# A change to a kernel

A Trainium2 kernel in raw Bass. Each change is traced through the code before it is run; then its result is given, and at the end why.

## The inputs

From the reference program:

~~~python
D_MODEL = 1024
BATCH = 1
SEQ = 512
DEPTH = 1
GRID_W = 64
Q_BLOCK = 128
ROPE_THETA = 10000.0
EPS = 1e-6
H_A = 8
QK_NOPE = 64
QK_ROPE = 32
V_DIM_A = 64
Q_LORA = 256
KV_LORA = 128
H_B = 8
KV_B = 2
HD_B = 64
D_FF = 4 * D_MODEL
PLE_DIM = 256
IN_SPLITS = [Q_LORA, KV_LORA + QK_ROPE, H_B * HD_B, KV_B * HD_B, KV_B * HD_B, D_MODEL, D_MODEL]
D_IN = sum(IN_SPLITS)
DEPTH_2 = 2
N_A_LAYERS = DEPTH_2 // 2
N_B_LAYERS = DEPTH_2 - N_A_LAYERS
GDN_HEADS = 8
GDN_DK = 128
GDN_DV = 128
GDN_QK_WIDTH = GDN_HEADS * GDN_DK
GDN_V_WIDTH = GDN_HEADS * GDN_DV
GDN_CONV = 4
GDN_CHUNK = 64
GDN_IN_WIDTH = 2 * GDN_QK_WIDTH + 2 * GDN_V_WIDTH + 2 * GDN_HEADS
FOX_HEADS = 16
FOX_HD = 64
FOX_WIDTH = FOX_HEADS * FOX_HD
FOX_QBLOCK = 128
KV_WIDTH = 2 * FOX_WIDTH + FOX_HEADS
D_FF_2 = int(math.ceil(8 * D_MODEL / 3 / 256) * 256)
RMS_EPS = 1e-6
_drawn_inputs = setup_inputs
def setup_inputs(seed=0):
    out = dict(first_inputs(seed))
    for name, value in second_inputs(seed + 1).items():
        if name != "x":
            out[name + "_2"] = value
    return out
def setup_inputs(seed=0):
    import zlib
    import numpy as np
    out = dict(_drawn_inputs(seed))
    spreads = {}
    factors = {'g_mix': 4.895, 'g_qa': 8.0, 'g_kva': 5.612, 'g_qn': 8.0, 'g_kn': 8.0, 'g_ple': 25.83}
    for name, (base, spread) in spreads.items():
        noise = np.random.default_rng([zlib.crc32(name.encode()), seed]).standard_normal(out[name].shape)
        drawn = base * np.exp(spread * noise) if base else spread * noise
        out[name] = __import__('jax').numpy.asarray(drawn.astype(out[name].dtype))
    for name, factor in factors.items():
        out[name] = (out[name] * factor).astype(out[name].dtype)
    return out
~~~

## The kernel

This version passes the check below. Parts that the changes do not touch are left out, as marked.

~~~python
import math
import numpy as np
P = 128
T = 512
TT = T // P
D = 1024
DT = D // P
EPS = 1e-6
GRID_W = 64
ROPE_THETA = 10000.0
HEADS = 8
NOPE, ROPE, DV_A = 64, 32, 64
# ... lines 13 to 23 left out
GDN_QKV = 3 * GH * P
FOX_HEADS, FOX_HD = 16, 64
D_FF2 = 2816
CHUNK = 2048
# ... lines 28 to 54 left out
        at, n = CONST_AT[name]
# ... lines 56 to 81 left out
class Chunk:
    def __init__(self, first, i=0, per_turn=0):
        assert per_turn % 2 == 0
        self.slot = first % 2
        self.number = first + i * per_turn if per_turn else first
        self.uses = first // 2 + 1 + i * (per_turn // 2) if per_turn else first // 2 + 1
        self.first, self.i, self.per_turn = first, i, per_turn
class Stage:
    def __init__(self, nc, label, place=None, at=None):
        from contextlib import ExitStack
        self.nc, self.label, self.stack, self.sems = nc, label, ExitStack(), []
        self.place, self.at = place, at
# ... lines 94 to 124 left out
        self.high = enter(nc.sbuf_tensor("weights_high", [P, 2, CHUNK], f32r))
        self.low = enter(nc.sbuf_tensor("weights_low", [P, 2, CHUNK], f32r))
        self.loaded = [enter(nc.semaphore(f"weights_loaded_{s}")) for s in range(2)]
        self.high_ready = enter(nc.semaphore("weights_high_ready"))
        self.low_ready = enter(nc.semaphore("weights_low_ready"))
        self.products = enter(nc.semaphore("products_done"))
# ... lines 131 to 137 left out
        self.width, self.tiles_before, tiles = [], [0], 0
# ... lines 139 to 160 left out
        at = names.index(name)
# ... lines 162 to 165 left out
    def split_high(self, act, chunk):
        if chunk.first >= self.total:
            return
        width = self.width[chunk.first]
        act.wait_ge(self.loaded[chunk.slot], 16 * chunk.uses)
        if chunk.first in self.apart:
            act.wait_ge(self.products, self.apart[chunk.first][2])
        elif chunk.first >= 2:
            act.wait_ge(self.products, self.tiles_at(chunk, -1))
        self.nc.scalar.copy(self.high_of(chunk.first)[:, 0:width],
                            self.raw[:, chunk.slot, 0:width]).then_inc(self.high_ready, 1)
    def tiles_at(self, chunk, by=0):
        at = self.tiles_before[chunk.first + by]
# ... lines 179 to 192 left out
    def split_low_vector(self, dve, n):
        if n >= self.total:
            return
        width = self.width[n]
        dve.wait_ge(self.high_ready, n + 1)
        self.nc.vector.tensor_tensor(out=self.low_of(n)[:, 0:width],
                                     in0=self.raw[:, n % 2, 0:width],
                                     in1=self.high_of(n)[:, 0:width].bitcast(self.f32),
                                     op=self.sub).then_inc(self.low_ready, 1)
    def split_low_all(self, pool, name):
        first = self.start[name] + 1
# ... lines 204 to 212 left out
    def parts(self, chunk, kt):
        width = self.width[chunk.first]
        return [x[:, 0:width].rearrange("p (k c) -> p k c", k=kt) for x in (self.high_of(chunk.first), self.low_of(chunk.first))]
# ... lines 216 to 220 left out
    def cols(matrix, kt, n, at, tiles=2):
# ... lines 222 to 229 left out
    def pairs(matrix, turns, start=0):
# ... lines 231 to 251 left out
        first = [GH * P + 256 * i for i in range(4)] + [256 * i for i in range(4)] + [2 * GH * P + 256 * i for i in range(4)]
        features = [cols(gdn, DT, 256, fixed(at)) for at in first]
        decay = cols(gdn, DT, 2 * GH, fixed(GDN_QKV + D), 1)
        gates = [halves(gdn, T, fixed(GDN_QKV + T * side), half) for side in range(2) for half in range(2)]
# ... lines 256 to 258 left out
        forget = cols(kv, DT, 256, fixed(2 * D + FOX_HEADS - 256), 1)
# ... lines 260 to 280 left out
def pack_weights(plan):
    chunks, shapes = [], []
    for name, segments in plan:
        shapes.append((name, [(turns, [(kt, cols, count) for kt, cols, _, count in items]) for turns, items in segments]))
        for turns, items in segments:
            for i in range(turns):
                for kt, cols, part, _ in items:
                    chunk = np.zeros((P, CHUNK), np.float32)
# ... lines 289 to 297 left out
    for name, tiles in GAIN_ROWS:
# ... lines 299 to 302 left out
def build_program(nc, w, plan, constants, tables, out):
# ... lines 304 to 311 left out
    def place(name, at, shape, dtype=mybir.dt.float32):
        under = int(at * 256)
        if under == 0:
            with nc.sbuf_tensor(name, shape, dtype) as tensor:
                return tensor
        with nc.sbuf_tensor(name + "_under", [P, under], mybir.dt.float32), nc.sbuf_tensor(name, shape, dtype) as tensor:
            return tensor
    def stage(label, at=None):
        return Stage(nc, label, place, at)
    with ctx:
        weights = Weights(nc, enter, plan, w["weights"])
        const = enter(nc.sbuf_tensor("const", [P, N_SMALL_CONST], f32))
        gains = enter(nc.sbuf_tensor("gains", [P, N_GAINS], f32))
        conv = enter(nc.sbuf_tensor("conv", [P, N_CONV], f32))
        x = enter(nc.sbuf_tensor("x_stream", [P, DT, T], f32))
        square_sum = enter(nc.sbuf_tensor("square_sum", [P, T], f32))
        psum = enter(nc.psum_tensor("psum", [P, 8, T], f32))
# ... lines 329 to 335 left out
        def product(bank, w_parts, a_parts, first, last):
            (wh, wl), (ah, al) = w_parts, a_parts
            nc.tensor.matmul(bank, wh, ah, start=first, stop=False)
            nc.tensor.matmul(bank, wh, al, start=False, stop=False)
            return nc.tensor.matmul(bank, wl, ah, start=False, stop=last)
        def product_by_parts(pe, k, banks, w_parts, x_parts, high_done, low_done):
# ... lines 342 to 344 left out
            for bank, sl in columns:
                nc.tensor.matmul(psum[:, bank, :], wh[:, k, sl], xh, start=k == 0, stop=False)
                nc.tensor.matmul(psum[:, bank, :], wl[:, k, sl], xh, start=False, stop=False)
            pe.wait_ge(low_done, k + 1)
            for bank, sl in columns:
                last = nc.tensor.matmul(psum[:, bank, :], wh[:, k, sl], xl, start=False, stop=k == DT - 1)
                if k == DT - 1:
                    last.then_inc(weights.products, 1)
# ... lines 353 to 359 stand in the diff
            k_pe, q_lat, kv_lat = place("k_pe", 118, [P, T]), place("q_lat", 120, [P, 2, T]), place("kv_lat", 124, [P, T])
            q_split, kv_split = place("q_split", 80, [P, 2, 2, T], f32r), place("kv_split", 126, [P, 2, T], f32r)
            table, squares, turned = place("table", 130, [P, 4, T]), place("row_squares_1", 138, [P, 2, T]), place("turned", 142, [P, 2, T])
            factor, latent_ring = place("factor_1", 146, [P, T]), place("latent_ring", 148, [P, 2, T])
            ring = [latent_ring[:, 0, :], latent_ring[:, 1, :], turned[:, 1, :]]
            values = q_lat[:, 0, :]
            q_rope = latent_ring
# ... lines 367 to 373 stand in the diff
            jobs += [(qk_b[:, n, :], turned[:, (n + 1) % 2, :], 2, HD_B ** -0.5 if n < 4 else 1.0) for n in range(6)]
# ... lines 375 to 378 left out
            with stage("front", 152) as s:
                entry = NextEntry(s, "mixer", lambda t: gain("g_mix", t), split, factor, 6, 7, squares)
# ... lines 381 to 383 left out
                freed, k_read, tanh_ready = s.sem("freed"), s.sem("k_read"), s.sem("tanh_ready")
# ... lines 385 to 388 left out
                head_squared, head_summed, head_mean, head_root, head_inverted, head_spread, normed = [s.sem("head_" + n) for n in (
# ... lines 390 to 396 stand in the diff
                def v_done(j):
                    return weights.tiles_before[latent_chunk + 1] + 2 * j + 2
                def gate_bank(g):
                    return {n_gates - 2: 7, n_gates - 1: 6}.get(g, (first_gate + g) % 4)
                def gate_done(g):
                    return weights.tiles_before[gate_chunk] + g + 1
                with nc.Block() as block:
# ... lines 404 to 417 left out
                    def _(pe):
# ... lines 419 to 492 left out
                        parts = weights.parts(Chunk(latent_chunk), 2)
# ... lines 494 to 500 left out
                        pe.wait_ge(freed, 10)
# ... lines 502 to 507 left out
                        parts = weights.parts(Chunk(latent_chunk + 1), 1)
                        latent = (kv_split[:, 0, :], kv_split[:, 1, :])
                        for j in range(TT):
                            if j >= 2:
                                pe.wait_ge(k_read, 2 * j - 2)
                            product(psum[:, 4 + j % 2, :], [y[:, 0, j * P:(j + 1) * P] for y in parts],
                                    latent, True, True).then_inc(weights.products, 1)
                            product(psum[:, free(first_v + j), :], [y[:, j * P:(j + 1) * P] for y in latent],
                                    [y[:, 0, HEADS * NOPE:] for y in parts], True, True).then_inc(weights.products, 1)
# ... lines 517 to 522 stand in the diff
                                pe.wait_ge(freed, first_gate + g - 1)
                                attn.first_scores(pe)
# ... lines 525 to 531 stand in the diff
                        weights.split_high(act, Chunk(c0))
                        act.wait_ge(gains_in, 16)
# ... lines 534 to 542 left out
                        for n in range(2):
                            act.wait_ge(freed, n + 1)
                            nc.scalar.activation(squares[:, n, :], q_lat[:, n, :], ACT.Square).then_inc(latent_squared, 1)
                        act.wait_ge(freed, 3)
# ... lines 547 to 551 left out
                        for n in range(3):
                            target = q_split[:, 0, n, :] if n < 2 else kv_split[:, 0, :]
                            act.wait_ge(latent_scaled, n + 1)
                            nc.scalar.copy(target, ring[n]).then_inc(latent_high, 1)
                        def head_square(n):
                            act.wait_ge(freed, 5 + n if n < 4 else 9)
# ... lines 558 to 561 left out
                            nc.scalar.activation(squares[:, n % 2, :], qk_b[:, n, :], ACT.Square).then_inc(head_squared, 1)
# ... lines 563 to 570 left out
                        for h in range(HEADS):
                            act.wait_ge(weights.products, k_done(h // 2))
                            nc.scalar.copy(k_a[0:NOPE, h, :], psum[(lower, upper)[h % 2], 4 + h // 2 % 2, :]).then_inc(k_read, 1)
# ... lines 574 to 578 left out
                        for g in range(n_gates):
                            if g == n_gates - 1:
# ... lines 581 to 587 stand in the diff
                    def _(pool):
                        pool.wait_ge(weights.products, weights.tiles_before[latent_chunk + 1])
                        pool.wait_ge(in_place, 1)
                        for h in range(HEADS):
                            nc.gpsimd.tensor_copy(k_a[NOPE:DQ_A, h, :], k_pe[NOPE:DQ_A, :]).then_inc(heads_filled, 1)
                        for h in range(HEADS):
# ... lines 594 to 601 left out
                    def _(dve):
                        def evict(m, target):
                            dve.wait_ge(weights.products, m + 1)
                            nc.vector.tensor_tensor(out=target, in0=psum[:, m % 4, :], in1=factor[:], op=ALU.mult).then_inc(freed, 1)
                        def low(c):
                            weights.split_low_vector(dve, c)
                        def rope_tile(n):
                            tile, buffer, at, scale = jobs[n]
                            if n >= n_a:
                                dve.wait_ge(normed, n - n_a + 1)
# ... lines 612 to 657 left out
                        for n in range(3):
                            parts = (q_split[:, 0, n, :], q_split[:, 1, n, :]) if n < 2 else (kv_split[:, 0, :], kv_split[:, 1, :])
# ... lines 660 to 688 left out
                        for j in range(TT):
                            dve.wait_ge(weights.products, v_done(j))
                            nc.vector.tensor_copy(v_a[:, j, :], psum[:, (first_v + j) % 4, :]).then_inc(freed, 1)
# ... lines 692 to 698 left out
                        for g in range(n_gates):
# ... lines 700 to 702 left out
                            nc.vector.tensor_tensor(out=gates[:, g, :], in0=psum[:, gate_bank(g), :], in1=factor[:],
                                                    op=ALU.mult).then_inc(freed, 1)
                            for n in rotations.get(g, ()):
                                rope_tile(n)
                            if g in spreads:
                                n = spreads[g]
                                dve.wait_ge(head_spread, n + 1)
# ... lines 710 to 724 stand in the diff
                self.small = place(label + "_small", at + 12, [P, 3, self.units])
                (self.scored, self.max_ready, self.exp_ready, self.inverted, self.normed, self.turned, self.turned_act, self.attended,
                 self.high_ready, self.stored) = [s.sem(f"{label}_{n}") for n in (
                    "scored", "max_ready", "exp_ready", "inverted", "normed", "turned", "turned_act", "attended", "high_ready", "stored")]
# ... lines 729 to 735 stand in the diff
                pair, qt = self.steps[step]
                n = self.keys(step)
                for head in range(2):
                    u = 2 * step + head
                    if u >= 4:
                        pe.wait_ge(self.max_ready if self.forget else self.exp_ready, u - 3)
                    query, key = pair.query(head, qt), pair.key(head, n)
# ... lines 743 to 752 left out
            def turn(self, pe, step):
                for u in (2 * step, 2 * step + 1):
                    pe.wait_ge(self.normed, u + 1)
# ... lines 756 to 758 left out
                        last = nc.tensor.transpose(psum[:, 4 + u % 2, kt * P:(kt + 1) * P],
                                                   self.prob_tiles[:, u % 6, kt * P:(kt + 1) * P], identity)
# ... lines 761 to 768 stand in the diff
                for kt in range(n):
                    for head in range(2):
                        last = nc.tensor.matmul(
                            psum[head * HD_B:(head + 1) * HD_B, self.result_bank(step), qt * P:(qt + 1) * P], pair.value(head, kt),
                            self.prob_t[:, (2 * step + head) % 6, kt * P:(kt + 1) * P], start=kt == 0, stop=kt == n - 1)
                last.then_inc(self.attended, 1)
            def first_scores(self, pe):
                if self.forget:
                    pe.wait_ge(self.causal.ready, self.causal.steps)
                self.score(pe, 0)
                self.score(pe, 1)
            def tensor(self, pe, result_bank_free=()):
                n = len(self.steps)
                for step in range(0, n, 2):
# ... lines 783 to 788 stand in the diff
                    if step >= 2:
                        self.attend(pe, step - 2)
                        self.attend(pe, step - 1)
                    self.turn(pe, step + 1)
            def last_results(self, pe):
                self.attend(pe, len(self.steps) - 2)
                self.attend(pe, len(self.steps) - 1)
            def wait_tile(self, pe, k):
                if k == 3:
                    self.last_results(pe)
                pe.wait_ge(self.stored, k + 1)
            def wait_bank(self, pe, bank):
                if bank < 4:
                    pe.wait_ge(self.max_ready if self.forget else self.exp_ready, self.units)
# ... lines 803 to 809 stand in the diff
                pair, n = self.steps[step][0], self.keys(step)
                for head in range(2):
                    u = 2 * step + head
                    dve.wait_ge(self.scored, u + 1)
                    if self.forget:
                        if u == 0:
                            pair.wait_decay(dve)
                        if u >= 4:
                            dve.wait_ge(self.exp_ready, u - 3)
                        nc.vector.tensor_tensor_reduce(
                            out=self.decayed[:, u % 4, 0:n], in0=psum[:, u % 4, 0:n], in1=pair.decay(head, n), scale=-1.0,
# ... lines 821 to 824 left out
            def store_low(self, dve, step):
# ... lines 826 to 833 stand in the diff
                nc.vector.reciprocal(self.small[:, 2, 2 * step:2 * step + 2],
# ... lines 835 to 837 left out
                for u in (2 * step, 2 * step + 1):
                    nc.vector.tensor_scalar(self.prob_tiles[:, u % 6, 0:n], self.prob_tiles[:, u % 6, 0:n], self.small[:, 2, u:u + 1], None,
                                            ALU.mult).then_inc(self.normed, 1)
# ... lines 841 to 845 left out
            def vector(self, dve):
                for step in range(0, len(self.steps), 2):
# ... lines 848 to 856 left out
                    else:
                        if step >= 2:
                            self.maximum(dve, step + 1)
# ... lines 860 to 865 stand in the diff
                    return
                n = self.keys(step)
                for u in (2 * step, 2 * step + 1):
# ... lines 869 to 871 left out
                    source = self.decayed[:, u % 4, 0:n] if self.forget else psum[:, u % 4, 0:n]
                    nc.scalar.activation(self.prob_tiles[:, u % 6, 0:n], source, ACT.Exp, bias=self.small[:, 0, u:u + 1],
                                         scale=-1.0 if self.forget else 1.0,
                                         accum_out=self.small[:, 1, u:u + 1]).then_inc(self.exp_ready, 1)
            def store_high(self, act, step):
# ... lines 877 to 883 stand in the diff
                    act.wait_ge(self.turned, u + 1)
                    if step >= 3:
                        act.wait_ge(self.attended, step - 2)
                    nc.scalar.copy(self.prob_t[:, u % 6, 0:n], psum[:, 4 + u % 2, 0:n]).then_inc(self.turned_act, 1)
# ... lines 888 to 890 left out
            def scalar(self, act):
                for step in range(0, len(self.steps), 2):
                    if not self.forget and step >= 2:
# ... lines 894 to 897 left out
                        self.store_high(act, step - 1)
# ... lines 899 to 904 stand in the diff
                self.n, self.q, self.k, self.v, self.out = n, q, k, v, n
            def query(self, head, qt):
                return self.q[0:DQ_A, 2 * self.n + head, qt * P:(qt + 1) * P]
            def key(self, head, n):
                return self.k[0:DQ_A, 2 * self.n + head, 0:n]
            def value(self, head, kt):
                at = (2 * self.n + head) * DV_A
                return self.v[:, kt, at:at + DV_A]
        class GroupedPair:
            def __init__(self, n, qk, v):
                self.n, self.qk, self.v, self.out = n, qk, v, HEADS // 2 + n
            def query(self, head, qt):
                return self.qk[head * HD_B:(head + 1) * HD_B, self.n, qt * P:(qt + 1) * P]
            def key(self, head, n):
                return self.qk[head * HD_B:(head + 1) * HD_B, HEADS // 2 + self.n // 2, 0:n]
            def value(self, head, kt):
                at = self.n // 2 * HD_B
                return self.v[:, kt, at:at + HD_B]
        class ForgetPair:
            def __init__(self, n, q, k, v, minus_c, minus_c_in):
                self.n, self.q, self.k, self.v, self.out = n, q, k, v, n
                self.minus_c, self.minus_c_in = minus_c, minus_c_in
# ... lines 927 to 937 left out
        def whole_tile(chunk, m, bank, split):
            high, low = weights.parts(Chunk(chunk), DT)
            sl = slice(m * P, (m + 1) * P)
# ... lines 941 to 944 left out
        class NextEntry:
            def __init__(self, s, prefix, gain_at, split, factor, sum_bank, spread_bank, squares=None, root=True):
                self.gain_at, self.split, self.factor, self.squares, self.root_taken = gain_at, split, factor, squares, root
                self.sum_bank, self.spread_bank = sum_bank, spread_bank
                self.stat = s.sbuf(prefix + "_entry_stat", [P, 4, TT], f32)
                (self.high_done, self.low_done, self.summed, self.mean, self.rooted, self.inverted, self.spread,
                 self.factor_ready) = [s.sem(f"{prefix}_entry_{n}") for n in (
                    "high_done", "low_done", "summed", "mean", "rooted", "inverted", "spread", "factor_ready")]
                if squares is not None:
                    self.squared, self.accumulated = s.sem(prefix + "_entry_squared"), s.sem(prefix + "_entry_accumulated")
# ... lines 955 to 961 left out
            def square(self, act, k):
                ring = self.squares.shape[1]
# ... lines 964 to 975 left out
            def first_chunks(self, pe, start, banks):
                lag = 1 if start + 1 in weights.apart else 4
                for i in range(DT + lag):
                    for c, k in ((0, i), (1, i - lag)):
# ... lines 980 to 988 left out
                        for m in range(2):
                            sl = slice(m * P, (m + 1) * P)
# ... lines 991 to 1022 left out
        class Merge:
            def __init__(self, s, attended, gates, merged, part):
                self.attended, self.gates, self.merged, self.part, self.start = attended, gates, merged, part, weights.start["merge"]
                self.product_read, self.summed, self.high_ready, self.low_done = [
                    s.sem(f"merge_{n}") for n in ("product_read", "summed", "high_ready", "low_done")]
            def sync(self, sp):
                weights.load_for(sp, "merge")
            def tensor(self, pe):
                for i in range(2):
                    for c in range(2):
                        chunk = self.start + 2 * i + c
                        pe.wait_ge(weights.low_ready, chunk + 1)
                        high, low = weights.parts(Chunk(chunk), 4)
                        for m in range(4):
                            if i == 1:
                                pe.wait_ge(self.product_read, 4 * c + m + 1)
                            sl = slice(m * P, (m + 1) * P)
# ... lines 1040 to 1046 stand in the diff
                for i in range(2):
                    weights.split_high(act, Chunk(self.start + 2 * i + 2))
                    for m in range(4):
                        act.wait_ge(self.summed, 4 * i + m + 1)
                        nc.scalar.activation(self.merged[:, 0, 4 * i + m, :], self.part[:, 0, m, :], ACT.Copy,
                                             scale=0.5).then_inc(self.high_ready, 1)
                    weights.split_high(act, Chunk(self.start + 2 * i + 3))
            def vector(self, dve):
                def gate(i, c, m):
                    chunk = self.start + 2 * i + c
                    dve.wait_ge(weights.products, weights.tiles_before[chunk] + m + 1)
# ... lines 1058 to 1061 left out
                def low(i, m):
                    dve.wait_ge(self.high_ready, 4 * i + m + 1)
# ... lines 1064 to 1080 left out
        class MixerOut:
            def __init__(self, s, merge, entry):
                self.merge, self.entry, self.start = merge, entry, weights.start["mixer_out"]
                self.added = s.sem("mixer_added")
            def sync(self, sp):
                weights.load_for(sp, "mixer_out")
            def tensor(self, pe):
                start, merged = self.start, self.merge.merged
# ... lines 1089 to 1123 left out
            def __init__(self, s, before, entry, following, embedding, hidden_high, hidden_low, rings):
                self.before, self.entry, self.following, self.embedding = before, entry, following, embedding
                self.hidden = (hidden_high, hidden_low)
                self.relu, self.square, self.scaled = [rings[:, at:at + 2, :] for at in (0, 2, 4)]
                self.start = weights.start["mlp"]
                self.rectified, self.squared, self.high_ready, self.hidden_ready, self.read, self.added = [s.sem(f"mlp_{n}") for n in (
                    "rectified", "squared", "high_ready", "hidden_ready", "read", "added")]
# ... lines 1131 to 1261 left out
            def __init__(self, s, p_tiles, p_split, kept):
                self.p_tiles, self.p_split, self.kept, self.start = p_tiles, p_split, kept, weights.start["ple"]
                self.p_in, self.high_ready, self.low_ready, self.read = [s.sem(f"p_{n}") for n in ("in", "high_ready", "low_ready", "read")]
# ... lines 1265 to 1275 left out
            def tensor(self, pe, mlp):
                pe.wait_ge(self.low_ready, 2)
                pe.wait_ge(weights.low_ready, self.start + 1)
                parts = weights.parts(Chunk(self.start), 2)
                for m in range(DT):
                    pe.wait_ge(mlp.read, DT + m + 1)
                    for k in range(2):
                        last = product(psum[:, mlp.out_bank[m], :], [y[:, k, m * P:(m + 1) * P] for y in parts],
                                       (self.p_split[:, 0, k, :], self.p_split[:, 1, k, :]), k == 0, k == 1)
                    last.then_inc(weights.products, 1)
# ... lines 1286 to 1289 left out
            def __init__(self, s, entry, embedding, following, rings):
                self.entry, self.embedding, self.following = entry, embedding, following
                self.pre, self.tanh, self.gated = [rings[:, at:at + 2, :] for at in (0, 2, 4)]
                self.start = weights.start["ple"] + 1
                self.tiles0 = weights.tiles_before[self.start]
                self.read, self.tanh_ready, self.gated_ready, self.added = [
                    s.sem(f"ple_{n}") for n in ("read", "tanh_ready", "gated_ready", "added")]
# ... lines 1297 to 1587 left out
            def __init__(self, s, banks, last_tiles, floor, turned_x, end_gain, results, junk):
                self.banks, self.last_tiles, self.floor = banks, last_tiles, floor
                self.turned_x, self.end_gain, self.results, self.junk = turned_x, end_gain, results, junk
                self.stat = s.sbuf("end_stat", [P, 5, 2 * TT], f32)
                (self.gain_in, self.x_turned, self.x_kept, self.squared, self.half_mean, self.mean, self.rooted, self.inverted,
                 self.scaled, self.added, self.stored) = [s.sem("end_" + n) for n in (
                    "gain_in", "x_turned", "x_kept", "squared", "half_mean", "mean", "rooted", "inverted", "scaled", "added", "stored")]
# ... lines 1595 to 1661 left out
            def __init__(self, s, label, split, closing, before=None):
                self.start, self.label = weights.start[label], label
                self.split, self.closing, self.before, self.chunks = split, closing, before, DT // 2
# ... lines 1665 to 1711 left out
            def __init__(self, s, label, entry, before, closing, hidden, ring):
                self.label, self.start, self.entry, self.before, self.closing = label, weights.start[label], entry, before, closing
                self.f_tiles, self.down_chunks = D_FF2 // P, D_FF2 // 256
                self.hidden, self.by_tokens = hidden, isinstance(closing, TokenClosing)
                self.gate, self.tanh, self.gated, self.inner = [ring[:, at:at + 2, :] for at in (0, 2, 4, 6)]
                (self.gate_ready, self.tanh_ready, self.gated_ready, self.inner_ready, self.high_ready, self.hidden_ready) = [
                    s.sem(f"{label}_{n}") for n in (
                        "gate_ready", "tanh_ready", "gated_ready", "inner_ready", "high_ready", "hidden_ready")]
# ... lines 1720 to 1834 left out
        def copy_to(target, scale=None):
# ... lines 1836 to 2672 left out
                            nc.vector.tensor_tensor(out=split[:, 1, at, n * P:(n + 1) * P], in0=result(("turn", n, half)),
                                                    in1=split[:, 0, at, n * P:(n + 1) * P].bitcast(f32), op=ALU.subtract).then_inc(turn_low, 1)
# ... lines 2675 to 2718 left out
            def __init__(self, ready, rows, bias):
                self.ready, self.rows, self.bias = ready, rows, bias
# ... lines 2721 to 2732 left out
        class ForgetIn:
            def __init__(self, s, entry, before, query_gain, query_split, keys, queries, values, minus_c, minus_c_in, rows):
# ... lines 2735 to 2739 left out
                self.kept = nc.dram_tensor("minus_c_rows", (FOX_HEADS, T), f32, kind="Internal").ap()
# ... lines 2741 to 2806 left out
            def values_out(self, act, side, j):
                act.wait_ge(weights.products, self.value_done(side, j))
                nc.scalar.activation(self.values[:, j, side * T:(side + 1) * T], psum[:, self.value_banks[side][j], :], ACT.Copy,
                                     scale=self.entry.stat[:, 2, j:j + 1]).then_inc(self.values_read, 1)
# ... lines 2811 to 2813 left out
            def scalar(self, act):
                start, entry = self.start, self.entry
                weights.split_high(act, Chunk(start + 2))
                for k in range(DT):
                    nc.scalar.activation(self.query_split[:, 0, k, :], x[:, k, :], ACT.Copy,
                                         scale=self.query_gain(k)).then_inc(self.query_high, 1)
# ... lines 2820 to 2842 left out
            def vector(self, dve):
# ... lines 2844 to 2865 left out
                nc.vector.tensor_tensor(out=self.f_raw, in0=psum[64:64 + FOX_HEADS, self.forget_bank, :],
                                        in1=entry.factor[64:64 + FOX_HEADS, :], op=ALU.mult).then_inc(self.gated, 1)
# ... lines 2868 to 2874 left out
                for o in range(4, 2 * DT):
# ... lines 2876 to 2884 left out
                    if o % 2:
                        weights.split_low_vector(dve, self.chunk_of(o) + 2)
# ... lines 2887 to 2897 stand in the diff
        z2, lower = place("gdn_z2", 0, [P, TT, D]), place("gdn_lower", 16, [P, TT, GH, P])
# ... lines 2899 to 2902 left out
        ring, hidden = place("ring2", 16, [P, 8, T]), place("hidden2", 64, [P, 2, D_FF2 // P, T], f32r)
        late, factor = place("late_squares", 136, [P, DT, T]), place("factor2", 152, [P, T])
# ... lines 2905 to 2908 left out
        decayed = place("decayed", 144, [P, 4, T])
        turned_x, end_gain = place("turned_x", 0, [P, TT, D]), place("end_gain", 32, [P, D])
        end_results, end_junk = place("end_results", 36, [P, 2 * TT, T]), place("end_junk", 52, [P, 2, T])
        class Ahead:
            def __init__(self, s, residual_factor):
                mlp_entry = NextEntry(s, "mlp", lambda t: gain("g_mlp", t), split, mlp_factor, 6, 7, row_squares, root=False)
# ... lines 2915 to 2921 stand in the diff
                self.ple = PleGate(s, ple_entry, self.embedding, self.final, ple_rings)
            def sync(self, sp):
                self.merge.sync(sp)
# ... lines 2925 to 2928 left out
            def tensor(self, pe):
                self.merge.tensor(pe)
                self.mixer_out.tensor(pe)
                self.mlp.tensor(pe)
                self.embedding.tensor(pe, self.mlp)
                self.ple.tensor(pe)
# ... lines 2935 to 2948 left out
        kept = [nc.dram_tensor(name, shape, f32, kind="Internal").ap() for name, shape in (
            ("gdn_rows", (2, TT * GH, P)), ("gdn_blocks", (4, TT, GH, SOLVE, SOLVE)),
            ("gdn_inverse", (4, TT, GH, SOLVE, SOLVE)), ("gdn_inverse_t", (4, TT, GH, SOLVE, SOLVE)))]
        kept.append(enter(nc.semaphore("gdn_inverse_in")))
        kept.append(enter(nc.semaphore("gdn_rows_out")))
        minus_c_in = enter(nc.semaphore("minus_c_loaded"))
        causal = CausalRows(enter(nc.semaphore("causal_ready")), *[place(name, at, [P, 2, P], bf16) for name, at in (
# ... lines 2956 to 2959 left out
        def projection(s, label, layer, entry, operand, before=None):
# ... lines 2961 to 2964 left out
        def feed_forward(s, layer, entry, before, following=None, next_chunk=None, next_squares=None):
            label = f"ffn{layer}"
# ... lines 2967 to 2977 left out
        with stage("mixed", 154) as s:
# ... lines 2979 to 2981 left out
            fox_entry = NextEntry(s, "fox_in", lambda t: gain("kv_norm_2", t), split, factor, 0, 1)
            ffn = feed_forward(s, 0, ffn_entry, mix_out.closing, fox_entry, weights.start["fox_in"] + 1, keys)
# ... lines 2984 to 2990 stand in the diff
            with nc.Block() as block:
# ... lines 2992 to 3068 left out
~~~

## The check

Each version is built for the chip and then run in the instruction-level simulator with its race detector on. The run must end, and the outputs must be finite and agree with the reference within bounds. A version can fail by a data race, a semaphore race, a deadlock, NaN or inf, wrong values, a read of memory that it has not written, or a refusal by the build. The simulator fills memory that was never written with NaN and refuses most reads of bytes that still belong to an earlier tile. The race detector takes semaphore waits and drains, with what follows from them, as order. Queue order serves between TensorE's matmuls and transposes, except in the row-tile case below; on another engine it does not order a compute instruction's write after an earlier compute instruction's read, whatever the distance. It also counts as data races, when nothing orders them, two engines on one PSUM bank and 32-partition quadrant, reads included; two matmuls from different row tiles of one tiling mode into one bank and quadrant; and two Pool instructions in which different Q7 cores both read or both write the same 16 partitions, the cores being counted from each operand's start partition. A wait on an engine's compute instruction covers its earlier compute instructions. Most reads of SBUF or PSUM bytes last written under another tensor's name are refused, padding included.

## Change 1, to the kernel above

~~~diff
--- before.py
+++ after.py
@@ -353,7 +353,7 @@
         def block_one(gates, split):
             q_a, k_a = place("q_a", 64, [P, HEADS, T]), place("k_a", 80, [P, HEADS, T])
             v_a, qk_b, v_b = place("v_a", 96, [P, TT, HEADS * DV_A]), place("qk_b", 104, [P, 6, T]), place("v_b", 116, [P, TT, KV_B * HD_B])
-            pairs = [LatentPair(n, q_a, k_a, v_a) for n in range(HEADS // 2)] + [GroupedPair(n, qk_b, v_b) for n in range(HEADS // 2)]
+            pairs = [GroupedPair(n, qk_b, v_b) for n in range(HEADS // 2)] + [LatentPair(n, q_a, k_a, v_a) for n in range(HEADS // 2)]
             front(gates, split, q_a, k_a, v_a, qk_b, v_b, pairs)
         def front(gates, split, q_a, k_a, v_a, qk_b, v_b, pairs):
             c0, latent_chunk, gate_chunk = weights.start["mixer_in"], weights.start["latent_up"], weights.start["gates"]
@@ -367,7 +367,7 @@
             first_q = 10
             first_v = first_q + Q_TILES
             first_gate = first_v + TT
-            n_gates, n_q = 2 * DT, HEADS // 2
+            n_gates, n_q = 2 * DT - 4, HEADS // 2
             lower, upper = slice(0, HD_B), slice(HD_B, P)
             jobs = [(k_pe[:], turned[:, 0, :], 0, 1.0)]
             jobs += [(q_rope[:, n, :], (q_lat[:, 1, :], kv_lat[:])[n], 0, DQ_A ** -0.5) for n in range(2)]
@@ -390,7 +390,8 @@
                     "squared", "summed", "mean", "root", "inverted", "spread", "normed")]
                 swapped, scaled, turned_scaled, in_place, heads_filled = [s.sem(n) for n in (
                     "swapped", "scaled", "turned_scaled", "in_place", "heads_filled")]
-                attn = Attention(s, "attn", pairs, split, at=118)
+                last_gates = LastGates(gates, split, factor, n_gates, freed, first_gate, tanh_ready)
+                attn = Attention(s, "attn", pairs, attended, at=118, beside=last_gates)
                 other_half = [(lane + ROPE // 2) % ROPE for lane in range(ROPE)]
                 def k_done(i):
                     return weights.tiles_before[latent_chunk + 1] + 2 * i + 1
@@ -517,6 +518,8 @@
                         for g in range(n_gates):
                             if g % 2 == 0:
                                 chunk_ready(gate_chunk + g // 2)
+                            if g == n_gates - 2:
+                                pe.wait_ge(normed, 6)
                             if g == n_gates - 1:
                                 pe.wait_ge(heads_filled, 3 * HEADS)
                                 pe.wait_ge(in_place, len(jobs) - 2)
@@ -525,7 +528,7 @@
                             whole_tile(gate_chunk + g // 2, g % 2, free(first_gate + g) if g < n_gates - 2 else gate_bank(g), split)
                             if g in spreads:
                                 spread_heads(spreads[g])
-                        attn.tensor(pe, [(freed, first_gate + n_gates)])
+                        attn.tensor(pe)
                         attn.last_results(pe)
                     @block.scalar
                     def _(act):
@@ -581,7 +584,7 @@
                                 attn.first_exponents(act)
                             act.wait_ge(freed, first_gate + g + 1)
                             nc.scalar.activation(gates[:, g, :], gates[:, g, :], ACT.Tanh, scale=0.5).then_inc(tanh_ready, 1)
-                            if g % 2 and g < n_gates - 1:
+                            if g % 2:
                                 weights.split_high(act, Chunk(gate_chunk + g // 2 + 2))
                         attn.scalar(act)
                     @block.gpsimd
@@ -710,15 +713,55 @@
                                 tile = qk_b[:, n, :]
                                 nc.vector.scalar_tensor_tensor(out=tile, in0=tile, scalar=gain("g_qn" if n < 4 else "g_kn"),
                                                                in1=psum[:, 6 + n % 2, :], op0=ALU.mult, op1=ALU.mult).then_inc(normed, 1)
-                            if g % 2 and g < n_gates - 1:
+                            if g % 2:
                                 low(gate_chunk + g // 2 + 2)
                         attn.vector(dve)
+        def parts_of(tiles):
+            return [(tiles[:, 0, n, :], tiles[:, 1, n, :]) for n in range(DT)]
+        class LastGates:
+            def __init__(self, gates, split, factor, first, freed, freed_before, tanh_ready):
+                self.gates, self.split, self.factor, self.first = gates, split, factor, first
+                self.freed, self.freed_before, self.tanh_ready = freed, freed_before, tanh_ready
+                self.start, self.count = weights.start["gates"], 2 * DT - first
+            def chunk(self, g):
+                return self.start + g // 2
+            def part(self, pe, turn):
+                g, half = self.first + turn // 2, turn % 2
+                if turn < 2 * self.count:
+                    if half == 0:
+                        pe.wait_ge(weights.low_ready, self.chunk(g) + 1)
+                        pe.wait_ge(self.freed, self.freed_before + (self.first - 1 if turn == 0 else g))
+                    high, low = weights.parts(Chunk(self.chunk(g)), DT)
+                    sl = slice(g % 2 * P, (g % 2 + 1) * P)
+                    for k in range(half * DT // 2, (half + 1) * DT // 2):
+                        last = product(psum[:, 7, :], (high[:, k, sl], low[:, k, sl]),
+                                       (self.split[:, 0, k, :], self.split[:, 1, k, :]), k == 0, k == DT - 1)
+                    if half == 1:
+                        last.then_inc(weights.products, 1)
+            def wait_results(self, pe, pair):
+                pe.wait_ge(self.freed, self.freed_before + (self.first if pair == 0 else 2 * DT))
+            def part_scalar(self, act, turn):
+                if turn % 2 and turn < 2 * self.count:
+                    g = self.first + turn // 2
+                    act.wait_ge(self.freed, self.freed_before + g + 1)
+                    nc.scalar.activation(self.gates[:, g, :], self.gates[:, g, :], ACT.Tanh, scale=0.5).then_inc(self.tanh_ready, 1)
+                if turn == 4:
+                    weights.split_high(act, Chunk(self.start + DT))
+            def part_vector(self, dve, turn):
+                if turn % 2 and turn < 2 * self.count:
+                    g = self.first + turn // 2
+                    dve.wait_ge(weights.products, weights.tiles_before[self.start] + g + 1)
+                    nc.vector.tensor_tensor(out=self.gates[:, g, :], in0=psum[:, 7, :], in1=self.factor[:], op=ALU.mult).then_inc(self.freed, 1)
+                if turn == 4:
+                    weights.split_low_vector(dve, self.start + DT)
         class Attention:
-            def __init__(self, s, label, pairs, out_split, forget=False, prob=None, decayed=None, at=None, causal=None):
+            def __init__(self, s, label, pairs, out_parts, forget=False, prob=None, decayed=None, at=None, causal=None,
+                         beside=None):
+                self.beside = beside
                 self.order, self.ahead = ((0, 2, 3, 1), 2) if forget else (range(TT), 1)
                 self.steps = [(pair, qt) for pair in pairs for qt in self.order]
                 self.units = 2 * len(self.steps)
-                self.out_split, self.forget, self.decayed, self.causal = out_split, forget, decayed, causal
+                self.out_parts, self.forget, self.decayed, self.causal = out_parts, forget, decayed, causal
                 if prob is None:
                     prob, at = place(label + "_prob", at, [P, 6, T]), at + 12
                 self.prob_tiles, self.prob_t = prob, place(label + "_prob_t", at, [P, 6, T])
@@ -729,7 +772,18 @@
             def keys(self, step):
                 return (self.steps[step][1] + 1) * P if self.forget else T
             def result_bank(self, step):
-                return 6 + step // TT % 2
+                pair = step // TT
+                if self.beside is not None:
+                    return 7 if pair in (4, 6) else 6
+                return 6 + pair % 2
+            def wait_results(self, pe, pair):
+                if self.beside is None:
+                    if pair >= 2:
+                        pe.wait_ge(self.stored, pair - 1)
+                elif pair in (0, 4):
+                    self.beside.wait_results(pe, pair)
+                else:
+                    pe.wait_ge(self.stored, pair if pair < 4 else pair - 1)
             def score(self, pe, step):
                 if step >= len(self.steps):
                     return
@@ -761,8 +815,8 @@
                     last.then_inc(self.turned, 1)
             def attend(self, pe, step):
                 pair, qt = self.steps[step]
-                if step % TT == 0 and step >= 2 * TT:
-                    pe.wait_ge(self.stored, step // TT - 1)
+                if step % TT == 0:
+                    self.wait_results(pe, step // TT)
                 for head in range(2):
                     pe.wait_ge(self.turned_act, 2 * step + head + 1)
                 n = self.keys(step) // P
@@ -783,6 +837,8 @@
                     for later in range(max(step + self.ahead, 2), step + self.ahead + 2):
                         self.score(pe, later)
                     self.turn(pe, step)
+                    if self.beside is not None:
+                        self.beside.part(pe, step // 2)
                     if step == 2:
                         for semaphore, count in result_bank_free:
                             pe.wait_ge(semaphore, count)
@@ -803,7 +859,8 @@
                 elif bank < 6:
                     pe.wait_ge(self.turned_act, self.units)
                 else:
-                    pe.wait_ge(self.stored, len(self.steps) // TT - (bank == 6))
+                    last = [pair for pair in range(len(self.steps) // TT) if self.result_bank(pair * TT) == bank][-1]
+                    pe.wait_ge(self.stored, last + 1)
             def maximum(self, dve, step):
                 if step >= len(self.steps):
                     return
@@ -826,8 +883,8 @@
                 pair = self.steps[step][0]
                 if step % TT == TT - 1:
                     dve.wait_ge(self.high_ready, step // TT + 1)
-                    nc.vector.tensor_tensor(out=self.out_split[:, 1, pair.out, :], in0=psum[:, self.result_bank(step), :],
-                                            in1=self.out_split[:, 0, pair.out, :].bitcast(f32),
+                    high, low = self.out_parts[pair.out]
+                    nc.vector.tensor_tensor(out=low, in0=psum[:, self.result_bank(step), :], in1=high.bitcast(f32),
                                             op=ALU.subtract).then_inc(self.stored, 1)
             def normalise(self, dve, step):
                 dve.wait_ge(self.exp_ready, 2 * step + 2)
@@ -860,6 +917,8 @@
                         self.maximum(dve, step + 2)
                         if step >= 2:
                             self.normalise(dve, step + 1)
+                    if self.beside is not None:
+                        self.beside.part_vector(dve, step // 2)
                 self.store_low(dve, len(self.steps) - 1)
             def exponent(self, act, step):
                 if step >= len(self.steps):
@@ -877,7 +936,7 @@
                 pair = self.steps[step][0]
                 if step % TT == TT - 1:
                     act.wait_ge(self.attended, step + 1)
-                    nc.scalar.copy(self.out_split[:, 0, pair.out, :], psum[:, self.result_bank(step), :]).then_inc(self.high_ready, 1)
+                    nc.scalar.copy(self.out_parts[pair.out][0], psum[:, self.result_bank(step), :]).then_inc(self.high_ready, 1)
             def copies(self, act, step):
                 n = self.keys(step)
                 for u in (2 * step, 2 * step + 1):
@@ -899,6 +958,8 @@
                     self.copies(act, step + 1)
                     if self.forget:
                         self.exponent(act, step + 3)
+                    if self.beside is not None:
+                        self.beside.part_scalar(act, step // 2)
                 self.store_high(act, len(self.steps) - 1)
         class LatentPair:
             def __init__(self, n, q, k, v):
@@ -1040,7 +1101,7 @@
                             for k in range(4):
                                 a = 4 * c + k
                                 last = product(psum[:, 4 * c + m, :], (high[:, k, sl], low[:, k, sl]),
-                                               (self.attended[:, 0, a, :], self.attended[:, 1, a, :]), k == 0, k == 3)
+                                               self.attended[a], k == 0, k == 3)
                             last.then_inc(weights.products, 1)
             def scalar(self, act):
                 weights.split_high(act, Chunk(self.start + 1))
@@ -2887,11 +2948,14 @@
                 for n in range(self.last_query + 3, self.first_value + 5):
                     weights.split_low_vector(dve, start + n)
         gates, split = place("gates", 0, [P, 2 * DT, T]), place("split", 32, [P, 2, DT, T], f32r)
+        over_grouped, over_ring = [place(name, at, [P, n, T], f32r) for name, at, n in (("over_grouped", 104, 6), ("over_ring", 148, 2))]
+        grouped_low = [over_ring[:, 0, :], over_ring[:, 1, :], over_grouped[:, 4, :], over_grouped[:, 5, :]]
+        attended = parts_of(split)[0:HEADS // 2] + [(over_grouped[:, n, :], grouped_low[n]) for n in range(HEADS // 2)]
         block_one(gates, split)
-        merged, part = place("merged", 64, [P, 2, DT, T], f32r), place("part", 96, [P, 2, 4, T])
+        merged, part = place("merged", 64, [P, 2, DT, T], f32r), place("part", 120, [P, 2, 4, T])
         hidden_high, hidden_low = [place(name, at, [P, 16, T], f32r) for name, at in (("hidden_high", 0), ("hidden_low", 64))]
         mlp_rings, row_squares = place("mlp_rings", 96, [P, 6, T]), place("row_squares", 124, [P, 4, T])
-        p_tiles, p_split = place("p_tiles", 108, [P, 2, T]), place("p_split", 112, [P, 2, 2, T], f32r)
+        p_tiles, p_split = place("p_tiles", 137, [P, 2, T]), place("p_split", 112, [P, 2, 2, T], f32r)
         embedded, ple_rings = place("embedded", 64, [P, DT, T]), place("ple_rings", 80, [P, 6, T])
         mlp_factor, ple_factor = place("mlp_factor", 133, [P, T]), place("ple_factor", 135, [P, T])
         first_split = place("first_split", 0, [P, 2, DT, T], f32r)
@@ -2915,7 +2979,7 @@
                 ple_entry = NextEntry(s, "ple", lambda t: gain("g_ple", t), split, ple_factor, Mlp.out_bank[6], Mlp.out_bank[7],
                                       row_squares)
                 self.final = FinalEntry(s, first_split, split, scratch, residual_factor)
-                self.merge = Merge(s, split, gates, merged, part)
+                self.merge = Merge(s, attended, gates, merged, part)
                 self.mixer_out = MixerOut(s, self.merge, mlp_entry)
                 self.embedding = Embedding(s, p_tiles, p_split, embedded)
                 self.mlp = Mlp(s, self.mixer_out, mlp_entry, ple_entry, self.embedding, hidden_high, hidden_low, mlp_rings)
@@ -2984,7 +3048,7 @@
             fox_in = ForgetIn(s, fox_entry, ffn.closing, lambda t: gain("pre_mix_norm_2", DT + t), query_split, keys,
                               queries, values, minus_c, minus_c_in, ring)
             fox = Attention(s, "fox", [ForgetPair(n, queries, keys, values, minus_c, minus_c_in) for n in range(FOX_HEADS // 2)],
-                            split, forget=True, prob=ring[:, 0:6, :], decayed=decayed, at=0, causal=causal)
+                            parts_of(split), forget=True, prob=ring[:, 0:6, :], decayed=decayed, at=0, causal=causal)
             last_entry = feed_forward_entry(s, 1)
             fox_out = projection(s, "fox_out", 1, last_entry, split, fox)
             last_ffn = feed_forward(s, 1, last_entry, fox_out.closing)
~~~

### Trace

1. Hunks in order.
 - `pairs`: GroupedPair first, LatentPair last.
 - `n_gates` 16 to 12.
 - `last_gates` is built; `Attention` gets `attended` and `beside`.
 - PE gains `wait_ge(normed, 6)` at g = 10.
 - `attn.tensor(pe)` loses its freed list.
 - The guards `g < n_gates - 1` go, for act and DVE.
 - New `LastGates`: gates 12 to 15, bank 7, semaphores freed, products, tanh_ready.
 - `result_bank` and `wait_results` are rewritten; stores go to `out_parts`; `wait_bank` computes the last pair of a bank.
 - `beside.part*` calls run once per two steps.
 - Merge reads `attended[a]`.
 - Places: over_grouped 104–116, over_ring 148–152, part 120–136, p_tiles 137–141.
 - Fox passes `parts_of(split)`.

2. Pair order: is everything that GroupedPair(0) reads ready at `first_scores`? Steps 0 and 1 read qk_b tile 0 and key tile 4. PE waits `heads_filled, 3 * HEADS`, `in_place, len(jobs) - 2` and `freed, first_gate + g - 1`. jobs holds 1 + 2 + 6 = 9 entries, so the count is 7. If every job raised in_place, tile 4 would be the eighth and uncovered.

3. Testing that count: the two q_rope jobs have their own buffers, `q_lat[:, 1, :]` and `kv_lat`, while k_pe and the six heads share `turned`. The small statistics lie at 118 + 12 + 12 = 142 KiB, the bytes of `turned[:, 0, :]`, which the last head job (n = 5) uses. In the passing kernel those statistics follow the in_place wait through scored, so 7 likely covers the last head job too. That fits in_place being raised by k_pe and six heads, with the q_rope results finished through heads_filled. The body of `rope_tile` is left out. On this reading the wait covers tiles 0 to 5.

4. Shortened gate loop: the maps `spreads` and `rotations` are left out. The normed wait at g = 10 needs spreads keys up to 9, and the in_place wait at g = 11 needs rotations keys up to 10. A later key would hang. No printed line puts one there, so this remains open as a risk.

5. Front banks: `gate_bank` gives gate 10 bank 7 and gate 11 bank 6. The head spreads use banks 6 and 7, read by the DVE instructions that raise normed; the added wait for 6 precedes both gates. Closed.

6. LastGates on PE: turn = step // 2.
 - Turn 0 (step 0): g = 12, k 0..3, waits freed ≥ first_gate + 11, so gate 10 has left bank 7.
 - Turn 1: k 4..7, products raised.
 - Turn 2: g = 13 waits first_gate + 13, gate 12 evicted.
 - Turn 7 (step 14): g = 15.
 The start flag is at k = 0 only, and the matmuls interleaved between the halves use banks 0–6. The Trainium skill says `first_mm` clears only its own bank, so bank 7's sum survives.

7. Do the new waits form a cycle? DVE `part_vector(1)` at the end of iteration 2 needs PE part(1), which follows turn(2). That needs normed for step 2, issued before it, and exponents from act; the act wait on gate 12's freed comes at its iteration end. PE then needs freed ≥ first_gate + 12 for pair 0, raised by gate 11 in the front loop. At turn 4 act's `split_high(start + 8)` waits for gates 12 and 13, done by PE at step 6; DVE's low split waits on act's high. Every edge points forward.

8. Weight chunks: the loop's odd g = 1..11 prepares start + 2 to start + 7; turn 4 prepares start + 8, the merge's first. `Merge.scalar` begins at start + 1, so none is skipped or doubled. The slot of start + 8 was last read by chunk start + 6, whose products are waited for.

9. Result banks: pairs 0–3 bank 6, 4 bank 7, 5 bank 6, 6 bank 7, 7 bank 6. Pair 1 waits stored ≥ 1, pair 3 ≥ 3; pair 4 waits freed for all 16 gates; pair 5 ≥ 4 (pair 3), pair 6 ≥ 5 (pair 4), pair 7 ≥ 6 (pair 5). Could pair 1 wait for ever? PE attends step 3 in iteration 4; act runs `store_high(3)` in its iteration 4; step 4 is attended in PE iteration 6. The DVE `store_low` call inside the loop is left out; only the final call with n − 1 is printed. On the printed lines no cycle appears.

10. Overwrites by stores: pair n's high lands on qk_b tile n, after attended covers all its scores. Low of pair 2 lands on tile 4, keys of pairs 0 and 1; low of pair 3 on tile 5 after its own last score. over_ring covers latent_ring, whose readers finished before heads_filled. Latent stores into split 0..3 begin after step 19, while gate matmuls end at step 14; attended covers those earlier matmuls. Each byte Merge reads is written under `attended`'s own names.

11. Merge areas: attended lies at 32–48, 104–116 (low of pairs 2, 3 at 112–116), 148–152, and the low half of split. part at 120–136 clears these. row_squares at 124 and the factor at 133 share bytes with part, but serve the entry that follows mixer_out products, themselves dependent on merged low. p_split at 112 overlaps 112–116; its writing lines are left out, so whether it precedes the last merge product cannot be traced. p_tiles end at 141, past ple_factor's 137.

12. `wait_bank` for fox: bank 6 gives pair 6 and stored 7, bank 7 gives 8, the old values. Merge's `product` unpacks the tuples `attended[a]` rightly: a = 0..3 latent, 4..7 grouped, matching `pair.out`. The outputs are f32r and `high.bitcast(f32)` is read as before.

13. Weighing: no certain fault was found. What stays open is a late key in the hidden maps (hang) and an early p_split write (race). The riskiest new access is key tile 4 read by the first scores, closed by `pe.wait_ge(in_place, len(jobs) - 2)` as read in step 3. The forecast is a pass.

Verdict before the run: it passes the check (chance of passing: 69 in 100).

### Result

The version passed the check. It also gave the right result on a Trainium2 chip.

## Why change 1 passed

A near version read memory that it had not written, or went out of bounds:

~~~text
RuntimeError: Attempt to read data for sbuf tensor factor_1 (id: 48) accessed memory that's potentially conflicting with
  - grouped_low (line 317, 
~~~

From that version to this one:

~~~diff
--- before.py
+++ after.py
@@ -2949,6 +2949,7 @@
                     weights.split_low_vector(dve, start + n)
         gates, split = place("gates", 0, [P, 2 * DT, T]), place("split", 32, [P, 2, DT, T], f32r)
-        grouped_high, grouped_low = [place(name, at, [P, HEADS // 2, T], f32r) for name, at in (("grouped_high", 104), ("grouped_low", 143))]
-        attended = parts_of(split)[0:HEADS // 2] + [(grouped_high[:, n, :], grouped_low[:, n, :]) for n in range(HEADS // 2)]
+        over_grouped, over_ring = [place(name, at, [P, n, T], f32r) for name, at, n in (("over_grouped", 104, 6), ("over_ring", 148, 2))]
+        grouped_low = [over_ring[:, 0, :], over_ring[:, 1, :], over_grouped[:, 4, :], over_grouped[:, 5, :]]
+        attended = parts_of(split)[0:HEADS // 2] + [(over_grouped[:, n, :], grouped_low[n]) for n in range(HEADS // 2)]
         block_one(gates, split)
         merged, part = place("merged", 64, [P, 2, DT, T], f32r), place("part", 120, [P, 2, 4, T])
~~~

The place that could most easily break is `factor_1`, placed at 146 KiB with shape [P, T], so 146 to 148. `LastGates.part_vector` reads it as `in1=self.factor[:]` for gates 12 to 15. The last read is at turn 7 (step 14), after attention results have begun to be stored.

The near version placed `grouped_low` at 143 with four 2 KiB tiles, 143 to 151. Tile 1, the low half of pair 1, covered 145 to 147. PE issues gate 15's second half in iteration 14. Before that, iteration 10 attends step 8, which waits `stored` for 2. So pair 1's low half was already on half of `factor_1` when gate 15 was evicted. The message names `factor_1` and `grouped_low`; the reading instruction is likely a gate eviction, since the message does not print it. The rule that refuses it is the check's own: most reads of bytes last written under another tensor's name are refused.

`over_ring` starts at 148, where `factor_1` ends. The other two low halves go to tiles 4 and 5 of `over_grouped` (112 to 116). Tile 4 holds the keys of pairs 0 and 1, tile 5 those of pairs 2 and 3. Pair 2's and pair 3's low halves are stored only after their last attended step, so those keys are finished.

The trace in hindsight. The outcome was right, but the trace never tested the risk the near version shows: no step sets the new low halves against `factor_1`. Step 10 came closest, settling tiles 4 and 5 and `over_ring` over `latent_ring`.

Step 11 is false in "attended lies at 32–48": only four tiles of `split` are used, so the ranges are 32 to 40 and 48 to 56. Step 13's choice of key tile 4 as the riskiest access rests on step 3's guess at `rope_tile`.

Steps 4, 8, 9 and 11 also leaned on left-out lines (`rotations`, `spreads`, `apart`, the `store_low` call, the `p_split` writer). The pass settles step 4's hang and step 11's early write: this version has neither in the simulator.

To carry over. When work such as gate evictions is moved into a later phase, list every operand it still reads and check each new placement written in that phase against those bytes up to the last read.
